# A change to a kernel

A Trainium2 kernel in raw Bass. Each change is traced through the code before it is run; then its result is given, and at the end why.

## The inputs

From the reference program:

~~~python
D_MODEL = 1024
BATCH = 1
SEQ = 512
DEPTH = 1
HEAD_DIM = 64
GRID_W = 64
NA_HEADS = 8
NA_WIN_ROWS = 8
NA_WIN_COLS = 16
DIL_GROUPS = ((128, 1), (512, 4), (2048, 16))
DIL_HEADS_PER_GROUP = 4
N_DIL_GROUPS = len(DIL_GROUPS)
NA_WIDTH = NA_HEADS * HEAD_DIM
DIL_WIDTH = N_DIL_GROUPS * DIL_HEADS_PER_GROUP * HEAD_DIM
DIL_OUT_WIDTH = DIL_HEADS_PER_GROUP * HEAD_DIM
N_BRANCHES = 2
IN_COLS = 3 * (NA_WIDTH + DIL_WIDTH) + N_BRANCHES * D_MODEL
N_EXPERTS = 64
TOP_K = 8
N_EXPERT_GROUPS = 8
TOP_GROUPS = 4
EXPERT_DIM = 256
ROUTED_SCALE = 2.5
EXPERT_BLOCK = 256
ALIBI_MAX = 8.0
EPS = 1e-6
NEG_INF = -1e30
kernel_name = 'hybrid_natten_dilated_moe_encoder'
_drawn_inputs = setup_inputs
def setup_inputs(seed: int = 0) -> dict:
    key = jax.random.key(seed)
    ks = jax.random.split(key, 24)
    D = D_MODEL
    F = EXPERT_DIM
    f32 = jnp.float32
    def nrm(k, shape, fan_in, gain=1.0):
        return jax.random.normal(k, shape, f32) * (gain * fan_in ** -0.5)
    def small(k, shape, s):
        return jax.random.normal(k, shape, f32) * s
    return {
        'x': jax.random.normal(ks[0], (BATCH, SEQ, D), f32),
        'c': jax.random.normal(ks[1], (BATCH, D), f32),
        'w_ada': nrm(ks[2], (DEPTH, D, 6 * D), D, 0.5),
        'b_ada': small(ks[3], (DEPTH, 6 * D), 0.02),
        'g_mix': 1.0 + small(ks[4], (DEPTH, D), 0.05),
        'w_in': nrm(ks[5], (DEPTH, D, IN_COLS), D),
        'b_gate': small(ks[6], (DEPTH, N_BRANCHES * D), 0.02),
        'rpb': small(ks[7], (DEPTH, NA_HEADS, 2 * NA_WIN_ROWS - 1, 2 * NA_WIN_COLS - 1), 0.05),
        'w_pa': nrm(ks[8], (DEPTH, NA_WIDTH, D), NA_WIDTH),
        'w_pb': nrm(ks[9], (DEPTH, DIL_OUT_WIDTH, D), DIL_OUT_WIDTH),
        'w_o': nrm(ks[10], (DEPTH, D, D), D),
        'g_ffn': 1.0 + small(ks[11], (DEPTH, D), 0.05),
        'w_router': nrm(ks[12], (DEPTH, D, N_EXPERTS), D),
        'e_bias': small(ks[13], (DEPTH, N_EXPERTS), 0.01),
        'we_gate': nrm(ks[14], (DEPTH, N_EXPERTS, D, F), D),
        'we_up': nrm(ks[15], (DEPTH, N_EXPERTS, D, F), D),
        'we_down': nrm(ks[16], (DEPTH, N_EXPERTS, F, D), F),
        'ws_gate': nrm(ks[17], (DEPTH, D, F), D),
        'ws_up': nrm(ks[18], (DEPTH, D, F), D),
        'ws_down': nrm(ks[19], (DEPTH, F, D), F),
        'g_final': 1.0 + small(ks[20], (D,), 0.05),
    }
def setup_inputs(seed=0):
    import zlib
    import numpy as np
    out = dict(_drawn_inputs(seed))
    spreads = {}
    factors = {'g_mix': 3.042, 'b_gate': 7.776, 'rpb': 8.0}
    for name, (base, spread) in spreads.items():
        noise = np.random.default_rng([zlib.crc32(name.encode()), seed]).standard_normal(out[name].shape)
        drawn = base * np.exp(spread * noise) if base else spread * noise
        out[name] = __import__('jax').numpy.asarray(drawn.astype(out[name].dtype))
    for name, factor in factors.items():
        out[name] = (out[name] * factor).astype(out[name].dtype)
    return out
~~~

## The kernel

This version passes the check below. Parts that the changes do not touch are left out, as marked.

~~~python
from contextlib import ExitStack
# ... lines 2 to 7 stand in the diff
ALU = mybir.AluOpType
ACT = mybir.ActivationFunctionType
AX = mybir.AxisListType
P = 128
D = 1024
S = 512
NT = S // P
KD = D // P
HD = 64
GRID = 64
ROWS = S // GRID
NAH, WR, WC = 8, 8, 16
NG, GH = 3, 4
RADIUS = 64
DIL = (1, 4, 16)
NE, TOPK, NGRP, TOPG, FE = 64, 8, 8, 4, 256
# ... lines 24 to 26 left out
SCALE = HD ** -0.5
SLOPES = [2.0 ** (-8.0 * (i + 1) / (NG * GH)) for i in range(NG * GH)]
RPBH = (2 * WR - 1) * (2 * WC - 1)
RPBW = 2 * WC - 1
BT = (NAH - 1) * RPBH + (ROWS - 1) * RPBW + 48
RPAD = WC
CW = 256
DIL0 = 3 * NAH * HD
GATE0 = DIL0 + 3 * NG * GH * HD
CHUNKS = ([0, 256, 512, 768] + [DIL0 + CW * i for i in range(6)] + [1024, 1280]
          + [DIL0 + 1536 + CW * i for i in range(3)] + [GATE0 + CW * i for i in range(8)])
N_QK, N_V, N_GATE = 10, 5, 8
QK_UNITS, V_UNITS, GATE_UNITS = 2 * N_QK, 2 * N_V, 2 * N_GATE
VSTAGE = 4
UNITS = QK_UNITS + V_UNITS
WSLOTS = 3
ADA_CHUNKS = 2 * KD
NEAR = [[0, 1], [0, 1, 2], [1, 2, 3], [2, 3]]
# ... lines 45 to 50 left out
HEAD_OF = []
BIAS_OF = []
_h = _b = -1
for _kind, _g, _hh, _t in JOBS:
    if _t in (None, 0):
        _h += 1
    if _kind != "band" or _t == 0:
        _b += 1
    HEAD_OF.append(_h)
    BIAS_OF.append(_b)
# ... lines 61 to 79 stand in the diff
    dil_dram = nc.dram_tensor("dil_dram", [2, S, 264], F32, kind="Internal").ap()
    xn_dram = nc.dram_tensor("xn_dram", [S, D], F32, kind="Internal").ap()
    pair_dram = nc.dram_tensor("pair_dram", [S * TOPK, D], F32, kind="Internal").ap()
    with ExitStack() as ctx:
        def sb(name, shape, dt=F32):
# ... lines 85 to 113 stand in the diff
        prod = [at(B_TMP + 1024 * i, 1024).rearrange("p (n f) -> p n f", n=NT) for i in range(2)]
        merged = at(A_HT, 4096).rearrange("p (k t) -> p k t", k=KD)
        wo = at(B_WO, 8192).rearrange("p (k f) -> p k f", k=KD)
        x2 = at(B_X, 4096).rearrange("p (n d) -> p n d", n=NT)
        xs = at(C_XS, 4096).rearrange("p (n d) -> p n d", n=NT)
        ytmp = [at(B_OGN + 512 * i, 512) for i in range(4)]
        h2T = at(C_H2T, 4096).rearrange("p (k t) -> p k t", k=KD)
        ysh = at(C_YSH, 4096).rearrange("p (n d) -> p n d", n=NT)
        wgu = [at(SLOT[i], 4096).rearrange("p (a k f) -> p a k f", a=2, k=KD) for i in range(4)]
        wd = [at(SLOT[i] + 4096, 2048).rearrange("p (k f) -> p k f", k=2) for i in range(4)]
# ... lines 124 to 148 left out
        modc = sb("modc", [P, 6, KD])
        a1 = sb("a1", [P, KD])
        a2 = sb("a2", [P, KD])
        bg_rows = sb("bg_rows", [16, P])
        bg_half = sb("bg_half", [P, 16])
# ... lines 154 to 168 left out
        dist = [sb(f"dist{g}", [P, 384 if g == 0 else P]) for g in range(NG)]
# ... lines 170 to 178 left out
        before = sb("before", [P, NGRP, NGRP])
# ... lines 180 to 202 left out
        bank = [ctx.enter_context(nc.psum_tensor(f"bank{i}", [P, 512], F32)) for i in range(8)]
        ps_proj, ps_s, ps_t, ps_o = bank[0:2], bank[2:4], bank[4:6], bank[6:8]
# ... lines 205 to 212 left out
        s_w = [sem(f"s_w_{i}") for i in range(WSLOTS)]
# ... lines 214 to 233 left out
        act_c = sem("act_c")
        dve_one = sem("dve_one")
        dve_tab = sem("dve_tab")
        dve_ada = sem("dve_ada")
        dve_rs = sem("dve_rs")
        dve_var = sem("dve_var")
        act_ss = sem("act_ss")
        act_sd = sem("act_sd")
        act_cth = sem("act_cth")
        act_xs = sem("act_xs")
        dve_mod = sem("dve_mod")
        act_bt = sem("act_bt")
# ... lines 246 to 251 stand in the diff
        act_ev = sem("act_ev")
        dve_ev = sem("dve_ev")
        act_gate = sem("act_gate")
        pe_vT = sem("pe_vT")
        act_vout = sem("act_vout")
        dve_vout = sem("dve_vout")
        pe_s = sem("pe_s")
        dve_ttr = sem("dve_ttr")
        act_exp = sem("act_exp")
        pe_t = sem("pe_t")
# ... lines 262 to 313 left out
        def bview(src, off, dims):
            return bass.AP(tensor=src.tensor, offset=src.offset + off, ap=[list(src.ap[0])] + dims)
        def unit_places(u):
            if u < QK_UNITS:
                dst = qkt[:, u, :]
                g = -1 if u < 8 else (u - 8) % 6 // 2
            else:
                dst = vT[u % VSTAGE]
                g = -1 if u < QK_UNITS + 4 else (u - QK_UNITS - 4) // 2
            if g < 0:
                return dst.rearrange("p (t r c) -> p r t c", t=NT, r=ROWS), \
                    (lambda a: a.rearrange("p (r t c) -> p r t c", t=NT, r=ROWS))
# ... lines 326 to 331 stand in the diff
        def _(sp):
            def ada_src(part, k):
                return w_ada[0].rearrange("(p k) n -> p k n", k=KD)[:, k, 2048 * part:2048 * (part + 1)]
            sp.dma_start(c_col[:], c.rearrange("a (p k) -> (a p) k", k=KD)).then_inc(s_small, 16)
            sp.dma_start(bada[:], b_ada[0].rearrange("(s p k) -> p s k", s=6, k=KD)).then_inc(s_small, 16)
            sp.dma_start(gmix[:], g_mix[0].rearrange("(p k) -> p k", k=KD)).then_inc(s_small, 16)
            sp.dma_start(gffn[:], g_ffn[0].rearrange("(p k) -> p k", k=KD)).then_inc(s_small, 16)
            sp.dma_start(x_first, xt).then_inc(s_x, 16)
# ... lines 340 to 366 stand in the diff
                    for r in range(4):
                        sp.dma_start(d2[r], og[2][32 * r:32 * r + 32, :, :]).then_inc(s_dil, 16)
            sp.wait_ge(s_dil, 80)
            sp.wait_ge(pe_pv, NJ)
            for i in range(2):
                sp.dma_start(ogn[1 + i], dil_dram[i].rearrange("(n p) f -> p n f", p=P)).then_inc(s_ogn, 16)
            sp.dma_start(wpa, w_pa[0].rearrange("(k p) f -> p k f", p=P)).then_inc(s_wp, 16)
            sp.dma_start(wpb, w_pb[0].rearrange("(k p) f -> p k f", p=P)).then_inc(s_wp, 16)
            sp.wait_ge(pe_unit, UNITS + GATE_UNITS)
            sp.dma_start(wo, w_o[0].rearrange("(k p) f -> p k f", p=P)).then_inc(s_wo, 16)
            sp.dma_start(x2, xt).then_inc(s_xr, 16)
            def w_expert(e, k, reused):
                gate = we_gate[0, e] if isinstance(e, int) else we_gate[0, bass.ds(e, 1)].rearrange("a d f -> (a d) f")
# ... lines 380 to 383 left out
                sp.dma_start(wgu[k][:, 0], gate.rearrange("(p k) f -> p k f", k=KD)).then_inc(s_wgu[k], 16)
# ... lines 385 to 426 left out
            for n in range(NT):
# ... lines 428 to 430 left out
                src = pair_dram[n * P * TOPK:(n + 1) * P * TOPK, :].rearrange("(p q) d -> p q d", q=TOPK)
                for i in (1, 0):
                    sp.dma_start(pairs[n % PBUF][:, :, 512 * i:512 * i + 512],
                                 src[:, :, 512 * i:512 * i + 512]).then_inc(s_pair[i][n % PBUF], 16)
# ... lines 435 to 439 left out
        def _(pool):
# ... lines 441 to 444 left out
                               pattern=[[-1, P]], channel_multiplier=1).then_inc(pool_c, 1)
            pool.affine_select(out=flip[:], in_=flip[:], compare_op=ALU.not_equal, fill=1.0, base=1 - P,
                               pattern=[[1, P]], channel_multiplier=1).then_inc(pool_c, 1)
            pool.iota(part_i[:, 0:1], pattern=[[0, 1]], base=0, channel_multiplier=1).then_inc(pool_c, 1)
            pool.iota(col_i, pattern=[[1, 384]], base=0, channel_multiplier=0).then_inc(pool_c, 1)
            pool.memset(tri[:], 1.0).then_inc(pool_c, 1)
            pool.memset(before[:], 1.0).then_inc(pool_c, 1)
            pool.wait_ge(pool_c, 8)
            pool.affine_select(out=tri[:], in_=tri[:], compare_op=ALU.is_gt, fill=0.0, base=0,
                               pattern=[[1, P]], channel_multiplier=-1).then_inc(pool_c, 1)
# ... lines 455 to 465 stand in the diff
                done = u
                if u >= 3:
                    pool.wait_ge(dve_ttr, last_of(BIAS_OF, u - 3) + 1)
                if kind == "na":
                    w = 16 * len(NEAR[t])
                    off = RPAD + 16 * NEAR[t][0] - 16 * t + h * RPBH
                    pool.tensor_tensor(bias[u % 3][:, 0:ROWS * w].rearrange("p (j r c) -> p j r c", r=ROWS, c=16),
                                       bview(bt8, off, [[16, w // 16], [RPBW, ROWS], [1, 16]]),
                                       bview(nmask[:, t, :], 0, [[16, w // 16], [0, ROWS], [1, 16]]),
                                       ALU.add).then_inc(pool_bias, 1)
                else:
# ... lines 477 to 482 stand in the diff
            pool.iota(slot_id[:, 1:4, :].rearrange("p b s -> p (b s)"), pattern=[[1, 3 * P]], base=P,
                      channel_multiplier=0, allow_small_or_imprecise_dtypes=True).then_inc(pool_c, 1)
            pool.iota(slot_id[:, 4, :], pattern=[[1, P]], base=0,
                      channel_multiplier=0, allow_small_or_imprecise_dtypes=True).then_inc(pool_c, 1)
            pool.memset(rhs9[:, :, :, 0, 2], 0.0).then_inc(pool_c, 1)
            for n in range(NT):
                pool.iota(rhs9[:, n, :, 0, 0], pattern=[[0, NE]], base=0, channel_multiplier=1,
                          allow_small_or_imprecise_dtypes=True).then_inc(pool_c, 1)
                pool.iota(rhs9[:, n, :, 1, 0], pattern=[[0, NE]], base=0, channel_multiplier=TOPK,
# ... lines 492 to 532 left out
        def _(act):
            act.wait_ge(dve_one, 2)
            act.dma_start(rpb_pad[0:RPAD], zero16[0, :]).then_inc(s_pad, 16)
            act.dma_start(rpb_pad[RPAD + NAH * RPBH:], zero16[0, :]).then_inc(s_pad, 16)
            act.dma_start(rpb_pad[RPAD:RPAD + NAH * RPBH], rpb[0].rearrange("h a b -> (h a b)")).then_inc(s_pad, 16)
            act.wait_ge(s_pad, 48)
            for r in range(ROWS):
                act.dma_start(bt_rev[16 * r:16 * r + 16, :],
                              bass.AP(tensor=rpb_pad.tensor, offset=rpb_pad.offset + RPBW * r,
                                      ap=[[1, 16], [1, BT]])).then_inc(s_btr, 16)
            act.wait_ge(s_small, 64)
            act.activation(c_th[:], c_col[:], ACT.Tanh, scale=0.5).then_inc(act_cth, 1)
            def sum_squares(src, junk, n, done):
# ... lines 546 to 552 stand in the diff
            for n in range(NT):
                act.activation(x_first[:, n, :], x_first[:, n, :], ACT.Copy,
                               scale=rs[:, n:n + 1]).then_inc(act_xs, 1)
# ... lines 556 to 563 stand in the diff
                    act.wait_ge(pe_vT, u - QK_UNITS - VSTAGE + 1)
                dst, of = unit_places(u)
                act.copy(dst, of(ps_proj[0][:, :])).then_inc(act_ev, 1)
            def v_out(f):
                act.wait_ge(pe_vT, f + 1)
                act.copy(vbuf[:, :, P * f:P * f + P],
                         bank[2 + f % 2][:, :].rearrange("p (n f) -> p n f", n=NT)).then_inc(act_vout, 1)
            for u in range(0, UNITS, 2):
                unit_out(u)
                if u == BT_UNIT:
                    for i in range(7):
                        act.wait_ge(pe_bt, i + 1)
                        w = min(512, BT - 512 * i)
                        act.activation(bt8[:, 512 * i:512 * i + w], bank[2 + i % 6][:, 0:w], ACT.Copy,
# ... lines 578 to 592 stand in the diff
                if kind == "group":
                    for q in range(NT):
                        w = slice(P * q, P * q + P)
                        ins = act.activation(prob[i % 2][:, w], sneg[i % 2][:, w], ACT.Exp, scale=-1.0,
                                             bias=og[g][:, q, 256 + h:257 + h],
                                             accum_out=og[g][:, q, 260 + h:261 + h])
                else:
                    w = P * len(NEAR[t])
                    nm = og[0][:, t, 256 + h:257 + h] if kind == "band" else nm_na[:, h, t:t + 1]
                    z = og[0][:, t, 260 + h:261 + h] if kind == "band" else z_na[:, h, t:t + 1]
# ... lines 603 to 611 stand in the diff
                gate_out(gate)
                gate += 1
            for k in range(4):
                act.wait_ge(pe_oT, k + 1)
                src = bank[2 + k][:, :].rearrange("p (t r c) -> p t r c", t=NT, r=ROWS)
                dst = oaT[:, k, :].rearrange("p (r t c) -> p t r c", t=NT, r=ROWS)
                act.copy(dst, src).then_inc(act_oT, 1)
            for n in range(NT):
                act.wait_ge(dve_u, 4 * n + 4)
                sum_squares(x2[:, n, :], xs[:, n, :], n, act_ss)
# ... lines 622 to 624 left out
                act.wait_ge(act_ss, NT + n + 1)
                act.activation(xs[:, n, :], x2[:, n, :], ACT.Copy, scale=rs[:, n:n + 1]).then_inc(act_xs, 1)
            for k in range(0, KD, 2):
                act.wait_ge(pe_h2, k + 1)
                act.activation(h2T[:, k, :], bank[k % 4][:, :], ACT.Identity, bias=modc[:, 3, k:k + 1],
                               scale=a2[:, k:k + 1]).then_inc(act_h2, 1)
            act.wait_ge(pe_rt, 1)
            act.activation(score.rearrange("p n e -> p (n e)"), bank[7][:, 0:NT * NE], ACT.Exp,
                           scale=-1.0).then_inc(act_rt, 1)
            for m in range(2):
                act.wait_ge(pe_sh, 2 * m + 1)
                act.activation(sh_tmp[:, m, :], bank[2 * m][:, :], ACT.Tanh, scale=0.5).then_inc(act_sh, 1)
            def shared_out(u):
                act.wait_ge(pe_sh, 4 + u + 1)
                act.activation(ysh[:, u // 2, 0:512], bank[2 + u % 4][:, :], ACT.Copy, scale=0.5).then_inc(act_ysh, 1)
            def rows_out(n, b):
                act.wait_ge(pe_ht, n + 1)
                for k in range(4):
                    ins = act.activation(hTs[b][:, k, :], bank[0][:, P * k:P * k + P], ACT.Identity,
                                         bias=modc[:, 3, k:k + 1], scale=a2[:, k:k + 1])
                ins.then_inc(act_ht, 1)
            def tanh(n, b):
                act.wait_ge(pe_gu, n + 1)
                act.activation(th[b], bank[2 + b][:, 0:FE], ACT.Tanh, scale=0.5).then_inc(act_th, 1)
            def y_out(n, k, e, scattered):
# ... lines 650 to 653 left out
                act.activation(ysb[k][:, 0:512], bank[4][:, :], ACT.Copy, scale=w).then_inc(act_y, 1)
# ... lines 655 to 690 left out
        def _(dve):
            steps = [0]
            def link(ins):
                steps[0] += 1
                ins.then_inc(dve_c, 1)
                dve.wait_ge(dve_c, steps[0])
# ... lines 697 to 701 left out
            link(dve.tensor_scalar(mtmp, col_f, cl[:, 0:1], -float(P), ALU.subtract, ALU.add))
# ... lines 703 to 732 left out
            def variance(n0, n1, done, v):
                dve.tensor_scalar(var[:, n0:n1], ss[:, n0:n1], 1.0 / D, EPS, ALU.mult, ALU.add).then_inc(done, 1)
                dve.wait_ge(done, v)
# ... lines 736 to 746 left out
            dve.wait_ge(act_ss, NT)
# ... lines 748 to 750 left out
            def accumulate(j):
                k = j % KD
                if j < KD:
                    src = ada_first[k]
                    dve.wait_ge(s_ada0[k], 16)
                else:
                    r = j - KD
                    src = ada_ring[r % 2]
                    dve.wait_ge(s_adar[r % 2], 16 * (r // 2 + 1))
                if k == 0:
                    if j:
                        dve.wait_ge(pe_mod, j // KD)
                    dve.tensor_scalar(acc, src, c_act[:, 0:1], None, ALU.mult).then_inc(dve_ada, 1)
                else:
                    dve.wait_ge(dve_ada, j)
                    dve.scalar_tensor_tensor(out=acc, in0=src, scalar=c_act[:, k:k + 1], in1=acc, op0=ALU.mult,
                                             op1=ALU.add).then_inc(dve_ada, 1)
            for j in range(KD):
                accumulate(j)
            dve.wait_ge(s_small, 64)
            dve.wait_ge(pe_mod, 1)
            link(dve.tensor_tensor(modc[:, 0:2, :], ps_proj[0][:, 0:16].rearrange("p (s k) -> p s k", s=2),
                                   bada[:, 0:2, :], ALU.add))
            dve.scalar_tensor_tensor(out=a1[:], in0=modc[:, 1, :], scalar=1.0, in1=gmix[:], op0=ALU.add,
                                     op1=ALU.mult).then_inc(dve_mod, 1)
# ... lines 776 to 783 stand in the diff
                    dve.wait_ge(pe_vT, u - QK_UNITS - VSTAGE + 1)
                dst, of = unit_places(u)
                dve.tensor_copy(dst, of(ps_proj[1][:, :])).then_inc(dve_ev, 1)
            def v_out(f):
                dve.wait_ge(pe_vT, f + 1)
                dve.tensor_copy(vbuf[:, :, P * f:P * f + P],
                         bank[2 + f % 2][:, :].rearrange("p (n f) -> p n f", n=NT)).then_inc(dve_vout, 1)
            def residual_gate(row, b0, half):
                for i in range(2):
                    o = row[:, 512 * i:512 * i + 512]
# ... lines 794 to 797 left out
            for u in range(1, UNITS, 2):
# ... lines 799 to 801 left out
                for _ in range(2):
                    if j < KD + ADA_CHUNKS:
                        accumulate(j)
                        j += 1
                if u == 9:
# ... lines 807 to 809 left out
                    dve.tensor_tensor(modc[:, 3, :], bank[4][:, 0:KD], bada[:, 3, :], ALU.add).then_inc(dve_mod, 1)
                if u == 17:
                    dve.wait_ge(pe_mod, 3)
                    residual_gate(gt2[:], 6, False)
                    link(dve.tensor_scalar(bg_half[:], bank[4][:, 16:32], 0.5, None, ALU.mult))
                    link(dve.tensor_tensor(modc[:, 4, :], bank[5][:, 0:KD], bada[:, 4, :], ALU.add))
                    dve.scalar_tensor_tensor(out=a2[:], in0=modc[:, 4, :], scalar=1.0, in1=gffn[:], op0=ALU.add,
# ... lines 817 to 819 left out
            def biased_scores(i):
# ... lines 821 to 825 left out
                bt = bias[BIAS_OF[i] % 3]
                pieces = []
                if kind == "group":
                    for q in range(NT):
                        pieces.append((slice(P * q, P * q + P), bt[:, 0:P], og[g][:, q, 256 + h:257 + h]))
                else:
                    w = P * len(NEAR[t])
                    if kind == "band":
                        o = P * (NEAR[t][0] - t + 1)
                        pieces.append((slice(0, w), bt[:, o:o + w], og[0][:, t, 256 + h:257 + h]))
                    else:
                        pieces.append((slice(0, w), bt[:, 0:w], nm_na[:, h, t:t + 1]))
                for w, b, nm in pieces:
                    ins = dve.tensor_tensor_reduce(out=sneg[i % 2][:, w], in0=ps_s[i % 2][:, w], in1=b,
                                                   scale=-SCALE, scalar=3e38, op0=ALU.add, op1=ALU.min,
# ... lines 841 to 849 left out
            def head_out(i):
# ... lines 851 to 855 left out
                src = ps_o[u % 2][:, 0:NT * HD].rearrange("p (n d) -> p n d", n=NT)
                if kind == "na":
                    link(dve.reciprocal(rz_na[:, h, :], z_na[:, h, :]))
                    dve.tensor_tensor(o_na[:, :, HD * h:HD * h + HD], src,
                                      bview(rz_na[:, h, :], 0, [[1, NT], [0, HD]]), ALU.mult).then_inc(dve_o, 1)
                else:
                    dve.tensor_copy(og[g][:, :, HD * h:HD * h + HD], src).then_inc(dve_o, 1)
# ... lines 863 to 870 left out
            nm = [ogn[g][:, :, 256:260] for g in range(NG)]
            zz = [ogn[g][:, :, 260:264] for g in range(NG)]
# ... lines 873 to 875 left out
            for g in range(NG):
                dve.tensor_tensor(lse[:, 4 + g], lse[:, 3], nm[g], ALU.subtract).then_inc(dve_lse, 1)
# ... lines 878 to 883 left out
            for g in range(NG):
# ... lines 885 to 888 left out
                                       bview(lse[:, g], 0, [[GH, NT], [1, GH], [0, HD]]), ALU.mult))
            weighted(prod[0], 0)
            weighted(prod[1], 1)
            link(dve.tensor_tensor(prod[0], prod[0], prod[1], ALU.add))
            weighted(prod[1], 2)
            dve.tensor_tensor(prod[0], prod[0], prod[1], ALU.add).then_inc(dve_ob, 1)
            for k in range(2):
                dve.wait_ge(pe_oT, 4 + k + 1)
                dve.tensor_copy(obT[:, k, :], bank[6 + k][:, :]).then_inc(dve_oT, 1)
            for m in range(KD):
# ... lines 899 to 907 stand in the diff
            dve.wait_ge(s_xr, 16)
            for n in range(NT):
                for i in range(2):
                    u = 2 * n + i
                    dve.wait_ge(pe_wo, u + 1)
                    cut = slice(512 * i, 512 * i + 512)
                    ut = prod[0].rearrange("p n f -> p (n f)")[:, cut]
                    if u >= 2:
                        dve.wait_ge(dve_u, 2 * u - 2)
                    dve.tensor_tensor(ut, bank[4 + u % 4][:, :], gt1[:, cut], ALU.mult).then_inc(dve_u, 1)
                    dve.wait_ge(dve_u, 2 * u + 1)
                    dve.tensor_tensor(x2[:, n, cut], x2[:, n, cut], ut, ALU.add).then_inc(dve_u, 1)
                dve.wait_ge(act_ss, NT + n + 1)
# ... lines 921 to 923 left out
            for k in range(1, KD, 2):
                dve.wait_ge(pe_h2, k + 1)
                dve.tensor_scalar(h2T[:, k, :], bank[k % 4][:, :], a2[:, k:k + 1], modc[:, 3, k:k + 1],
# ... lines 927 to 969 left out
            link(dve.tensor_tensor(wt, wt, rhs9[:, :, :, 2, 0], ALU.subtract))
            link(dve.tensor_copy(rhs9[:, :, :, 2, 1], wt))
            link(dve.tensor_tensor(wt, wt, rhs9[:, :, :, 2, 1], ALU.subtract))
# ... lines 973 to 1039 left out
            def rows_out(n, b):
                dve.wait_ge(pe_ht, n + 1)
                for k in range(4, KD):
                    ins = dve.tensor_scalar(hTs[b][:, k, :], bank[1][:, P * (k - 4):P * (k - 3)], a2[:, k:k + 1],
                                            modc[:, 3, k:k + 1], ALU.mult, ALU.add)
# ... lines 1045 to 1155 left out
        def _(pe):
            def bias_table():
                pe.wait_ge(s_btr, 16 * ROWS)
                for i in range(7):
                    w = min(512, BT - 512 * i)
                    if i == 0:
                        pe.wait_ge(act_hT, 4)
                        pe.wait_ge(dve_hT, 4)
                    if i == 6:
                        pe.wait_ge(act_bt, 1)
                    pe.matmul(bank[2 + i % 6][:, 0:w], flip[:], bt_rev[:, 512 * i:512 * i + w], start=True,
                              stop=True).then_inc(pe_bt, 1)
            pe.wait_ge(pool_c, 4)
            def x_transposes(k):
                for n in range(NT):
                    src = x_first[:, n, :].rearrange("p (f k) -> p k f", k=KD)[:, k, :]
                    mm = pe.transpose(bank[XT_BANK[k]][:, P * n:P * n + P], src, ident[:])
# ... lines 1173 to 1183 left out
            column(ps_proj[0][:, 0:8], 0)
            column(ps_proj[0][:, 8:16], D).then_inc(pe_mod, 1)
            x_transposes(6)
            pe.wait_ge(dve_mod, 1)
            x_transposes(7)
            def free_bank(u):
                if u < 2:
                    return
                if u - 2 >= UNITS:
                    pe.wait_ge(act_gate, u - 2 - UNITS + 1)
                elif u % 2:
# ... lines 1195 to 1204 stand in the diff
                if f >= 2:
                    pe.wait_ge(dve_vout if f % 2 else act_vout, (f - 2) // 2 + 1)
                for n in range(NT):
                    mm = pe.transpose(bank[2 + f % 2][:, P * n:P * n + P], vT[u % VSTAGE][:, P * n:P * n + P],
# ... lines 1209 to 1216 stand in the diff
                    pe.wait_ge(act_bt, 7)
                    for i in range(2):
                        pe.matmul(bank[2 + i][:, :], ones[:], acc[:, 512 * i:512 * i + 512], start=True, stop=True)
                    column(bank[4][:, 0:8], D).then_inc(pe_mod, 1)
                if u == 17:
                    pe.wait_ge(dve_ada, 3 * KD)
                    pe.wait_ge(dve_mod, 2)
                    pe.wait_ge(s_bg, 16)
                    column(bank[5][:, 0:8], 0)
                    pe.transpose(bank[4][:, 16:32], bg_rows[:], ident[0:16, 0:16])
                    for k in range(2):
# ... lines 1228 to 1237 stand in the diff
                    v_transposes(u - QK_UNITS - 1)
# ... lines 1239 to 1255 stand in the diff
                    return qkt[:, h // 2, :], qkt[:, 4 + h // 2, :], HD * (h % 2), HD * h
                n = g * GH + h
                return (qkt[:, 8 + n // 2, :], qkt[:, 14 + n // 2, :], HD * (n % 2), NAH * HD + HD * n)
            def scores(i):
                kind, g, h, t = JOBS[i]
                q, k, p0, _ = heads(kind, g, h)
                q, k = q[p0:p0 + HD, :], k[p0:p0 + HD, :]
                if i >= 2:
                    pe.wait_ge(dve_ttr, i - 1)
                dst = ps_s[i % 2]
                for q_tile in (range(NT) if t is None else [t]):
                    k0, w = (q_tile, 1) if t is None else (NEAR[t][0], len(NEAR[t]))
                    c0 = P * q_tile if t is None else 0
                    mm = pe.matmul(dst[:, c0:c0 + P * w], q[:, P * q_tile:P * q_tile + P],
# ... lines 1270 to 1280 left out
            def values(i):
# ... lines 1282 to 1287 left out
                for q in (range(NT) if t is None else [t]):
                    near = [q] if t is None else NEAR[t]
                    for j, kt in enumerate(near):
                        c0 = P * (q if t is None else j)
                        mm = pe.matmul(ps_o[u % 2][:, HD * q:HD * q + HD], pT[i % 2][:, c0:c0 + P],
                                       vbuf[:, kt, f:f + HD], start=(j == 0), stop=(j == len(near) - 1))
                mm.then_inc(pe_pv, 1)
            pe.wait_ge(act_vout, V_UNITS // 2)
            pe.wait_ge(dve_vout, V_UNITS // 2)
            pe.wait_ge(dve_mod, 3)
            for i in range(NJ + 2):
                if i < NJ:
                    scores(i)
                    gate_products(FILL * (i + 1))
                if 1 <= i <= NJ:
# ... lines 1303 to 1309 stand in the diff
                    mm = pe.transpose(bank[2 + k][:, P * t:P * t + P], o_na[:, t, P * k:P * k + P], ident[:])
                mm.then_inc(pe_oT, 1)
            pe.wait_ge(dve_ob, 1)
            for k in range(2):
                for n in range(NT):
                    mm = pe.transpose(bank[6 + k][:, P * n:P * n + P], prod[0][:, n, P * k:P * k + P], ident[:])
                mm.then_inc(pe_oT, 1)
            pe.wait_ge(act_gate, GATE_UNITS)
            pe.wait_ge(act_oT, 4)
            pe.wait_ge(dve_oT, 2)
            pe.wait_ge(s_wp, 32)
            for m in range(KD):
                if m >= 2:
                    pe.wait_ge(dve_m, 3 * (m - 2) + 2)
                for k in range(4):
                    pe.matmul(ps_proj[m % 2][:, :], wpa[:, k, P * m:P * m + P], oaT[:, k, :], start=(k == 0),
                              stop=(k == 3))
                for k in range(2):
                    mm = pe.matmul(ps_s[m % 2][:, :], wpb[:, k, P * m:P * m + P], obT[:, k, :], start=(k == 0),
# ... lines 1329 to 1341 left out
            for k in range(KD):
                if k >= 4:
                    pe.wait_ge(dve_h2 if k % 2 else act_h2, (k - 4) // 2 + 1)
                for n in range(NT):
                    src = xs[:, n, :].rearrange("p (f k) -> p k f", k=KD)[:, k, :]
                    mm = pe.transpose(bank[k % 4][:, P * n:P * n + P], src, ident[:])
# ... lines 1348 to 1411 left out
            def rows(n, b, gathered):
# ... lines 1413 to 1416 left out
                for k in range(KD):
                    src = xg[b].rearrange("p (f k) -> p k f", k=KD)[:, k, :]
                    mm = pe.transpose(bank[k // 4][:, P * (k % 4):P * (k % 4) + P], src, ident[:])
# ... lines 1420 to 1431 left out
            def act_transposes(n, b):
                pe.wait_ge(dve_act, n + 1)
                for j in range(2):
                    src = act_t[b].rearrange("p (f k) -> p k f", k=2)[:, j, :]
                    mm = pe.transpose(bank[7][:, P * j:P * j + P], src, ident[:])
# ... lines 1437 to 1516 left out
_INS = ["x", "c", "w_ada", "b_ada", "g_mix", "w_in", "b_gate", "rpb", "w_pa", "w_pb", "w_o", "g_ffn", "w_router",
# ... lines 1518 to 1532 left out
~~~

## The check

Each version is built for the chip and then run in the instruction-level simulator with its race detector on. The run must end, and the outputs must be finite and agree with the reference within bounds. A version can fail by a data race, a semaphore race, a deadlock, NaN or inf, wrong values, a read of memory that it has not written, or a refusal by the build. The simulator fills memory that was never written with NaN and refuses most reads of bytes that still belong to an earlier tile. The race detector takes semaphore waits and drains, with what follows from them, as order. Queue order serves between TensorE's matmuls and transposes, except in the row-tile case below; on another engine it does not order a compute instruction's write after an earlier compute instruction's read, whatever the distance. It also counts as data races, when nothing orders them, two engines on one PSUM bank and 32-partition quadrant, reads included; two matmuls from different row tiles of one tiling mode into one bank and quadrant; and two Pool instructions in which different Q7 cores both read or both write the same 16 partitions, the cores being counted from each operand's start partition. A wait on an engine's compute instruction covers its earlier compute instructions. Most reads of SBUF or PSUM bytes last written under another tensor's name are refused, padding included.

## Change 1, to the kernel above

~~~diff
--- before.py
+++ after.py
@@ -2,6 +2,7 @@
 import concourse.bass as bass
 from concourse import mybir
 F32 = mybir.dt.float32
+F32R = mybir.dt.float32r
 BF16 = mybir.dt.bfloat16
 I32 = mybir.dt.int32
 U32 = mybir.dt.uint32
@@ -61,19 +62,21 @@
 N_HEADS, N_BIAS = _h + 1, _b + 1
 def last_of(table, value):
     return max(i for i, x in enumerate(table) if x == value)
-A_QKT, A_V, A_HT, A_W, A_BT, A_JOB, A_GATE, A_O = 0, 10240, 15360, 19456, 25600, 29120, 33344, 41536
+A_QKT, A_V, A_HT, A_W, A_BT, A_JOB, A_GATE, A_LO = 0, 10240, 15360, 19456, 25600, 29120, 33344, 39488
+A_ONA, A_GATE2, A_OG = 4096, 6144, 43584
 A_END = 46784
-B_WPA, B_OAT, B_OGN, B_TMP, B_WO, B_X = 0, 6144, 10240, 12352, 19456, 27648
+B_WPA, B_WPB, B_OAT, B_OGN, B_TMP, B_WO, B_X = 0, 8192, 39488, 10240, 12352, 19456, 27648
 SLOT = [0, 12288, 18432, 6144]
 SLOT_WORDS = 6144
 C_XS, C_H2T, C_YSH, C_WR = 33344, 37440, 41536, 45632
 C_Y, C_OH, C_AT, C_ACT, C_XG, C_HTS = 24576, 26624, 27136, 31744, 33344, 35392
 XT_BANK = [2, 3, 4, 5, 6, 7, 1, 0]
+DIL_UNIT = 37
 BT_UNIT = 4
 PBUF = 3
 OVF = 2
 AHEAD = 4
-FILL = 2
+FILL = 7
 def build(nc, x, c, w_ada, b_ada, g_mix, w_in, b_gate, rpb, w_pa, w_pb, w_o, g_ffn, w_router, e_bias,
           we_gate, we_up, we_down, ws_gate, ws_up, ws_down, g_final, out):
     rpb_pad = nc.dram_tensor("rpb_pad", [2 * RPAD + NAH * RPBH], F32, kind="Internal").ap()
@@ -85,29 +88,37 @@
             return ctx.enter_context(nc.sbuf_tensor(name, shape, dt))
         def sem(name):
             return ctx.enter_context(nc.semaphore(name))
+        arena_at = (nc.sbuf_base + 31) // 32 * 32
         arena = sb("arena", [P, A_END])
+        def rounded(name, off, n):
+            return nc.alloc_sbuf_tensor_at(name, [P, n], F32R, offset=arena_at + 4 * off)[:]
         def at(off, n):
             return arena[:, off:off + n]
-        ada_first = [at(2048 * k, 2048) for k in range(7)] + [at(A_GATE + 4096, 2048)]
-        ada_ring = [at(A_GATE + 4096, 2048), at(A_GATE + 6144, 2048)]
-        x_first = at(A_GATE, 4096).rearrange("p (n d) -> p n d", n=NT)
+        ada_first = [at(2048 * k, 2048) for k in range(8)]
+        ada_ring = [at(A_V + 2048 * i, 2048) for i in range(2)]
+        x_junk = [at(A_BT + 1024 * n if n < 3 else A_OG, 1024) for n in range(NT)]
+        x_first = at(A_GATE + 2048, 4096).rearrange("p (n d) -> p n d", n=NT)
         acc = at(A_JOB, 2048)
-        bt_rev = at(A_O, BT)
+        bt_rev = at(A_JOB + 2048, BT)
         qkt = at(A_QKT, 10240).rearrange("p (m t) -> p m t", m=20)
         vbuf = at(A_V, 5120).rearrange("p (n f) -> p n f", n=NT)
-        hT = at(A_HT, 4096).rearrange("p (k t) -> p k t", k=KD)
+        h_hi = rounded("h_hi", A_HT, 4096).rearrange("p (k t) -> p k t", k=KD)
+        h_full = at(A_LO, 4096).rearrange("p (k t) -> p k t", k=KD)
+        h_lo = rounded("h_lo", A_LO, 4096).rearrange("p (k t) -> p k t", k=KD)
         vT = [at(A_GATE + 512 * i, 512) for i in range(VSTAGE)]
-        wbuf = [at(A_W + 2048 * i, 2048).rearrange("p (k f) -> p k f", k=KD) for i in range(WSLOTS)]
+        w_full = [at(A_W + 2048 * i, 1024) for i in range(WSLOTS)]
+        w_lo = [rounded(f"w_lo_{i}", A_W + 2048 * i, 1024) for i in range(WSLOTS)]
+        w_hi = [rounded(f"w_hi_{i}", A_W + 2048 * i + 1024, 1024) for i in range(WSLOTS)]
         bt8 = at(A_BT, BT)
         bias = [at(A_JOB + 384 * i, 384) for i in range(3)]
         sneg = [at(A_JOB + 1152 + 512 * i, 512) for i in range(2)]
         prob = [at(A_JOB + 2176 + 512 * i, 512) for i in range(2)]
         pT = [at(A_JOB + 3200 + 512 * i, 512) for i in range(2)]
-        gates = at(A_GATE, 8192).rearrange("p (m t) -> p m t", m=16)
-        o_na = at(A_O, 2048).rearrange("p (n f) -> p n f", n=NT)
-        og = [at(A_O + 2048 + 1056 * g, 1056).rearrange("p (n f) -> p n f", n=NT) for g in range(NG)]
+        gates = [at(A_GATE + 512 * m if m < 12 else A_GATE2 + 512 * (m - 12), 512) for m in range(16)]
+        o_na = at(A_ONA, 2048).rearrange("p (n f) -> p n f", n=NT)
+        og = [at(A_OG + 1056 * g, 1056).rearrange("p (n f) -> p n f", n=NT) for g in range(NG)]
         wpa = at(B_WPA, 4096).rearrange("p (k f) -> p k f", k=4)
-        wpb = at(B_WPA + 4096, 2048).rearrange("p (k f) -> p k f", k=2)
+        wpb = at(B_WPB, 2048).rearrange("p (k f) -> p k f", k=2)
         oaT = at(B_OAT, 2048).rearrange("p (k t) -> p k t", k=4)
         obT = at(B_OAT + 2048, 1024).rearrange("p (k t) -> p k t", k=2)
         ogn = [og[0]] + [at(B_OGN + 1056 * i, 1056).rearrange("p (n f) -> p n f", n=NT) for i in range(2)]
@@ -246,6 +257,10 @@
         pe_bt = sem("pe_bt")
         pe_mod = sem("pe_mod")
         pe_xT = sem("pe_xT")
+        pool_hlo = sem("pool_hlo")
+        dve_hfull = sem("dve_hfull")
+        act_whi = sem("act_whi")
+        pool_wlo = sem("pool_wlo")
         act_hT = sem("act_hT")
         dve_hT = sem("dve_hT")
         pe_unit = sem("pe_unit")
@@ -326,6 +341,8 @@
             if g == 0:
                 return dst, lambda a: a
             return dst.rearrange("p (r u) -> p u r", r=DIL[g]), lambda a: a.rearrange("p (u r) -> p u r", r=DIL[g])
+        def gates_by(step):
+            return UNITS + FILL * (step + 3) // (3 * KD) + 1
         xt = x[0].rearrange("(n p) d -> p n d", p=P)
         NJ = len(JOBS)
         @block.sync
@@ -340,27 +357,28 @@
             for k in range(KD):
                 sp.dma_start(ada_first[k], ada_src(0, k)).then_inc(s_ada0[k], 16)
             sp.dma_start(bg_rows[:], b_gate[0].rearrange("(m p) -> m p", p=P)).then_inc(s_bg, 16)
-            def w_chunk(i):
-                if i >= WSLOTS:
-                    sp.wait_ge(pe_unit, 2 * (i - WSLOTS + 1))
-                src = w_in[0].rearrange("(p k) n -> p k n", k=KD)[:, :, CHUNKS[i]:CHUNKS[i] + CW]
-                sp.dma_start(wbuf[i % WSLOTS], src).then_inc(s_w[i % WSLOTS], 16)
+            def w_unit(u):
+                if u >= WSLOTS:
+                    sp.wait_ge(pe_unit, u - WSLOTS + 1)
+                c0 = CHUNKS[u // 2] + P * (u % 2)
+                sp.dma_start(w_full[u % WSLOTS].rearrange("p (k f) -> p k f", k=KD),
+                             w_in[0].rearrange("(p k) n -> p k n", k=KD)[:, :, c0:c0 + P]).then_inc(s_w[u % WSLOTS], 16)
             def ada_chunk(j):
                 if j != 1:
                     sp.wait_ge(dve_ada, KD if j == 0 else KD + j - 1)
                 sp.dma_start(ada_ring[j % 2], ada_src(1 + j // KD, j % KD)).then_inc(s_adar[j % 2], 16)
-            for i in range(WSLOTS):
-                w_chunk(i)
+            for u in range(WSLOTS):
+                w_unit(u)
             ada_chunk(0)
             ada_chunk(1)
             sp.dma_start(gt1[:], b_ada[0, 2 * D:3 * D].partition_broadcast(P)).then_inc(s_rows, 16)
             sp.dma_start(gt2[:], b_ada[0, 5 * D:6 * D].partition_broadcast(P)).then_inc(s_rows, 16)
             sp.dma_start(ebias[:], e_bias[0].partition_broadcast(P)).then_inc(s_rows, 16)
-            for i in range(WSLOTS, len(CHUNKS)):
-                w_chunk(i)
-                for j in range(2 * (i - WSLOTS + 1), min(2 * (i - WSLOTS + 2), ADA_CHUNKS)):
-                    ada_chunk(j)
-                if i == 18:
+            for u in range(WSLOTS, UNITS + GATE_UNITS):
+                w_unit(u)
+                if 2 <= u - WSLOTS + 2 < ADA_CHUNKS:
+                    ada_chunk(u - WSLOTS + 2)
+                if u == DIL_UNIT:
                     sp.wait_ge(dve_o, 2 * GH)
                     sp.dma_start(dil_dram[0].rearrange("(p r) f -> p r f", r=4), og[1]).then_inc(s_dil, 16)
                     d2 = dil_dram[1].rearrange("(u t r) f -> r u t f", t=NT, r=4)
@@ -455,11 +473,22 @@
             pool.affine_select(out=before[:], in_=before[:], compare_op=ALU.is_gt, fill=0.0, base=0,
                                pattern=[[1, NGRP], [-1, NGRP]], channel_multiplier=0).then_inc(pool_c, 1)
             pool.memset(onesb[:], 1.0).then_inc(pool_c, 1)
+            def lo_part(lo, full, hi, ready, n, done):
+                pool.wait_ge(ready, n)
+                pool.tensor_tensor(lo, full, hi.bitcast(F32), ALU.subtract).then_inc(done, 1)
+            for k in range(0, KD, 2):
+                lo_part(h_lo[:, k, :], h_full[:, k, :], h_hi[:, k, :], act_hT, k // 2 + 1, pool_hlo)
+            for u in range(UNITS):
+                lo_part(w_lo[u % WSLOTS], w_full[u % WSLOTS], w_hi[u % WSLOTS], act_whi, u + 1, pool_wlo)
+            lo_done = UNITS
             done = -1
             pool.wait_ge(dve_tab, 4)
             pool.wait_ge(act_bt, 7)
             pool.wait_ge(pe_mod, 3)
             for j, (kind, g, h, t) in enumerate(JOBS):
+                while lo_done < min(gates_by(j), UNITS + GATE_UNITS):
+                    lo_part(w_lo[lo_done % WSLOTS], w_full[lo_done % WSLOTS], w_hi[lo_done % WSLOTS], act_whi, lo_done + 1, pool_wlo)
+                    lo_done += 1
                 u = BIAS_OF[j]
                 if u == done:
                     continue
@@ -477,6 +506,9 @@
                     w = 384 if kind == "band" else P
                     pool.tensor_scalar(bias[u % 3][:, 0:w], dist[g][:, 0:w], -SLOPES[g * GH + h] / SCALE, None,
                                        ALU.mult).then_inc(pool_bias, 1)
+            while lo_done < UNITS + GATE_UNITS:
+                lo_part(w_lo[lo_done % WSLOTS], w_full[lo_done % WSLOTS], w_hi[lo_done % WSLOTS], act_whi, lo_done + 1, pool_wlo)
+                lo_done += 1
             pool.wait_ge(dve_ob, 1)
             pool.iota(slot_id[:, 0, :], pattern=[[1, P]], base=4 * P,
                       channel_multiplier=0, allow_small_or_imprecise_dtypes=True).then_inc(pool_c, 1)
@@ -546,7 +578,7 @@
                 act.activation(junk, src, ACT.Square, accum_out=ss[:, n:n + 1]).then_inc(done, 1)
             act.wait_ge(s_x, 16)
             for n in range(NT):
-                sum_squares(x_first[:, n, :], at(A_HT + 1024 * n, 1024), n, act_ss)
+                sum_squares(x_first[:, n, :], x_junk[n], n, act_ss)
             act.wait_ge(dve_var, 1)
             act.activation(rt[:], var[:], ACT.Sqrt).then_inc(act_sd, 1)
             act.wait_ge(dve_rs, 1)
@@ -556,8 +588,15 @@
             act.wait_ge(dve_mod, 1)
             for k in range(0, KD, 2):
                 act.wait_ge(pe_xT, k + 1)
-                act.activation(hT[:, k, :], bank[XT_BANK[k]][:, :], ACT.Identity, bias=modc[:, 0, k:k + 1],
-                               scale=a1[:, k:k + 1]).then_inc(act_hT, 1)
+                act.activation(h_full[:, k, :], bank[XT_BANK[k]][:, :], ACT.Identity, bias=modc[:, 0, k:k + 1],
+                               scale=a1[:, k:k + 1]).then_inc(act_c, 1)
+                act.wait_ge(act_c, k // 2 + 1)
+                act.copy(h_hi[:, k, :], h_full[:, k, :]).then_inc(act_hT, 1)
+            def hi_part(u):
+                act.wait_ge(s_w[u % WSLOTS], 16 * (u // WSLOTS + 1))
+                act.copy(w_hi[u % WSLOTS], w_full[u % WSLOTS]).then_inc(act_whi, 1)
+            for u in range(WSLOTS):
+                hi_part(u)
             def unit_out(u):
                 act.wait_ge(pe_unit, u + 1)
                 if u >= QK_UNITS + VSTAGE:
@@ -578,15 +617,21 @@
                                        scale=1.0 / SCALE).then_inc(act_bt, 1)
                 if u >= QK_UNITS + 2:
                     v_out(u - QK_UNITS - 2)
+                hi_part(u + WSLOTS)
+                if u < UNITS - 2:
+                    hi_part(u + WSLOTS + 1)
             v_out(V_UNITS - 2)
             def gate_out(m):
                 act.wait_ge(pe_unit, UNITS + m + 1)
                 if m == 0:
                     act.wait_ge(dve_mod, 3)
-                act.activation(gates[:, m, :], ps_proj[m % 2][:, :], ACT.Tanh, bias=bg_half[:, m:m + 1],
+                act.activation(gates[m], ps_proj[m % 2][:, :], ACT.Tanh, bias=bg_half[:, m:m + 1],
                                scale=0.5).then_inc(act_gate, 1)
-            gate = 0
+            gate, hi_done = 0, UNITS + 2
             for i, (kind, g, h, t) in enumerate(JOBS):
+                while hi_done < min(gates_by(i), UNITS + GATE_UNITS):
+                    hi_part(hi_done)
+                    hi_done += 1
                 act.wait_ge(dve_ttr, i + 1)
                 if i >= 2:
                     act.wait_ge(pe_t, i - 1)
@@ -603,9 +648,11 @@
                     ins = act.activation(prob[i % 2][:, 0:w], sneg[i % 2][:, 0:w], ACT.Exp, scale=-1.0,
                                          bias=nm, accum_out=z)
                 ins.then_inc(act_exp, 1)
-                while gate < GATE_UNITS - 2 and 8 * (gate + 1) <= FILL * i:
+                while gate < GATE_UNITS - 2 and 3 * KD * (gate + 1) <= FILL * i:
                     gate_out(gate)
                     gate += 1
+            for u in range(hi_done, UNITS + GATE_UNITS):
+                hi_part(u)
             act.wait_ge(dve_lse, NG)
             act.activation(lse[:, 0:3], lse[:, 4:7], ACT.Exp).then_inc(act_lse, 1)
             while gate < GATE_UNITS:
@@ -776,8 +823,13 @@
             dve.wait_ge(dve_mod, 1)
             for k in range(1, KD, 2):
                 dve.wait_ge(pe_xT, k + 1)
-                dve.tensor_scalar(hT[:, k, :], bank[XT_BANK[k]][:, :], a1[:, k:k + 1], modc[:, 0, k:k + 1],
-                                  ALU.mult, ALU.add).then_inc(dve_hT, 1)
+                dve.tensor_scalar(h_full[:, k, :], bank[XT_BANK[k]][:, :], a1[:, k:k + 1], modc[:, 0, k:k + 1],
+                                  ALU.mult, ALU.add).then_inc(dve_hfull, 1)
+            for k in range(1, KD, 2):
+                dve.wait_ge(dve_hfull, k // 2 + 1)
+                link(dve.tensor_copy(h_hi[:, k, :], h_full[:, k, :]))
+                dve.tensor_tensor(h_lo[:, k, :], h_full[:, k, :], h_hi[:, k, :].bitcast(F32),
+                                  ALU.subtract).then_inc(dve_hT, 1)
             def unit_out(u):
                 dve.wait_ge(pe_unit, u + 1)
                 if u >= QK_UNITS + VSTAGE:
@@ -899,9 +951,9 @@
                 dve.wait_ge(pe_y, m + 1)
                 dve.wait_ge(act_gate, GATE_UNITS)
                 t1, t2 = ytmp[2 * (m % 2)], ytmp[2 * (m % 2) + 1]
-                dve.scalar_tensor_tensor(out=t1, in0=gates[:, m, :], scalar=1.0, in1=ps_proj[m % 2][:, :],
+                dve.scalar_tensor_tensor(out=t1, in0=gates[m], scalar=1.0, in1=ps_proj[m % 2][:, :],
                                          op0=ALU.add, op1=ALU.mult).then_inc(dve_m, 1)
-                dve.scalar_tensor_tensor(out=t2, in0=gates[:, KD + m, :], scalar=1.0, in1=ps_s[m % 2][:, :],
+                dve.scalar_tensor_tensor(out=t2, in0=gates[KD + m], scalar=1.0, in1=ps_s[m % 2][:, :],
                                          op0=ALU.add, op1=ALU.mult).then_inc(dve_m, 1)
                 dve.wait_ge(dve_m, 3 * m + 2)
                 dve.tensor_tensor(merged[:, m, :], t1, t2, ALU.add).then_inc(dve_m, 1)
@@ -1195,10 +1247,13 @@
                     pe.wait_ge(dve_ev, (u - 2) // 2 + 1)
                 else:
                     pe.wait_ge(act_ev, (u - 2) // 2 + 1)
-            def chunk(i):
-                pe.wait_ge(s_w[i % WSLOTS], 16 * (i // WSLOTS + 1))
-            pe.wait_ge(act_hT, 4)
-            pe.wait_ge(dve_hT, 4)
+            def product(u, i):
+                k = i // 3
+                w, h = [(w_hi, h_hi), (w_hi, h_lo), (w_lo, h_hi)][i % 3]
+                mm = pe.matmul(ps_proj[u % 2][:, :], w[u % WSLOTS][:, P * k:P * k + P],
+                               h[:, k, :], start=(i == 0), stop=(i == 3 * KD - 1))
+                if i == 3 * KD - 1:
+                    mm.then_inc(pe_unit, 1)
             def v_transposes(f):
                 u = QK_UNITS + f
                 pe.wait_ge(dve_ev if u % 2 else act_ev, u // 2 + 1)
@@ -1209,8 +1264,7 @@
                                       ident[:])
                 mm.then_inc(pe_vT, 1)
             for u in range(UNITS):
-                if u % 2 == 0:
-                    chunk(u // 2)
+                pe.wait_ge(pool_wlo, u + 1)
                 free_bank(u)
                 if u == 9:
                     pe.wait_ge(dve_ada, 2 * KD)
@@ -1228,10 +1282,13 @@
                         mm = pe.matmul(bank[6 + k][:, :], ones[:], acc[:, D + 512 * k:D + 512 * k + 512], start=True,
                                        stop=True)
                     mm.then_inc(pe_mod, 1)
-                for k in range(KD):
-                    mm = pe.matmul(ps_proj[u % 2][:, :], wbuf[u // 2 % WSLOTS][:, k, P * (u % 2):P * (u % 2) + P],
-                                   hT[:, k, :], start=(k == 0), stop=(k == KD - 1))
-                mm.then_inc(pe_unit, 1)
+                for i in range(3 * KD):
+                    if u == 0 and i == 0:
+                        pe.wait_ge(dve_hfull, 4)
+                    if u == 0 and i % 3 == 0:
+                        k = i // 3
+                        pe.wait_ge(dve_hT if k % 2 else pool_hlo, k // 2 + 1)
+                    product(u, i)
                 if u == BT_UNIT:
                     bias_table()
                 if u >= QK_UNITS + 1:
@@ -1239,17 +1296,12 @@
             v_transposes(V_UNITS - 1)
             gate_mm = [0]
             def gate_products(upto):
-                while gate_mm[0] < upto:
-                    m, k = gate_mm[0] // KD, gate_mm[0] % KD
-                    i = N_QK + N_V + m // 2
-                    if k == 0:
-                        if m % 2 == 0:
-                            chunk(i)
+                while gate_mm[0] < min(upto, 3 * KD * GATE_UNITS):
+                    m, i = gate_mm[0] // (3 * KD), gate_mm[0] % (3 * KD)
+                    if i == 0:
+                        pe.wait_ge(pool_wlo, UNITS + m + 1)
                         free_bank(UNITS + m)
-                    mm = pe.matmul(ps_proj[m % 2][:, :], wbuf[i % WSLOTS][:, k, P * (m % 2):P * (m % 2) + P],
-                                   hT[:, k, :], start=(k == 0), stop=(k == KD - 1))
-                    if k == KD - 1:
-                        mm.then_inc(pe_unit, 1)
+                    product(UNITS + m, i)
                     gate_mm[0] += 1
             def heads(kind, g, h):
                 if kind == "na":
@@ -1303,7 +1355,7 @@
                     transposes(i - 1)
                 if i >= 2:
                     values(i - 2)
-            gate_products(KD * GATE_UNITS)
+            gate_products(3 * KD * GATE_UNITS)
             pe.wait_ge(dve_o, N_HEADS)
             for k in range(4):
                 for t in range(NT):
~~~

### Trace

1. Hunks in order.
   - Header: `F32R`; new offsets `A_LO`, `A_ONA`, `A_GATE2`, `A_OG`, `B_WPB`, `B_OAT`; `DIL_UNIT = 37`, `FILL = 7`.
   - Views: `rounded` tensors lie over the arena (`h_hi`, `h_lo`, `w_lo`, `w_hi`). `ada_first`, `ada_ring`, `x_junk`, `x_first`, `bt_rev`, `gates`, `o_na`, `og`, `wpb` and `oaT` are placed.
   - Semaphores: `pool_hlo`, `dve_hfull`, `act_whi`, `pool_wlo`; helper `gates_by`.
   - SP: loads 46 units instead of 23 chunks. Pool: `lo_part`. ACT: `h_full`/`h_hi`, `hi_part`, new gate pacing. DVE: `h_full`/`h_hi`/`h_lo`. PE: 24 matmuls per unit, banks 0 and 1.

2. Arena words early on. `ada_first` is 0..16384 and `h_hi` 15360..19456. The `w` slots are 19456..25600, `x_junk` 25600..28672 and 43584..44608, `acc` 29120..31168. `bt_rev` is 31168..34688 (BT = 3255 + 217 + 48 = 3520), `x_first` 35392..39488, `h_full` 39488..43584, and `og` ends at 46752, under `A_END` 46784.
   - `h_hi` k = 0, 1 covers `ada_first[7]`. ACT and DVE write only after `dve_mod` 1, which follows all eight accumulates.
   - `ada_ring[0]`, `[1]` equal `ada_first[5]`, `[6]`. `ada_chunk(0)` waits `dve_ada` 8, and chunk 1 is issued after that wait.

3. Does `bt_rev` collide with `vT` (33344..35392)? They overlap up to 34688. `vT[0]` is written by ACT at u=20 after `pe_unit` 21; PE read `bt_rev` after unit 4, and a wait on a PE instruction covers earlier ones. Ordered. `vbuf` over `ada_ring` is written after `pe_vT`, behind PE's `dve_ada, 3 * KD` at u=17.

4. The same bytes under two names: `w_full` (arena) and `w_lo`. DMA writes arena; ACT reads `w_full` into `w_hi` after `s_w`. Pool waits `act_whi` u+1, reads `w_full` and `w_hi`, and writes `w_lo` in place, element on element. PE reads `w_lo` after `pool_wlo`. The next DMA into the slot waits `pe_unit, u - WSLOTS + 1`: for u=3 that is 1, unit 0 finished. So every read finds bytes last written under its own name. The unit's `s_w` value is 16*(u//3+1), and the next increment depends on the previous being consumed.

5. `h`, even k: ACT writes `h_full`, waits `act_c` k//2+1, copies to `h_hi`; Pool waits `act_hT` and writes `h_lo`. Odd k: `dve_hfull`, a linked copy, then the subtraction with `dve_hT`. Does `act_c` already carry counts? ACT lines before this point are all printed and none increments it. Later ACT lines, such as 655 to 690, are left out, so a later use cannot be settled here.

6. The removed PE waits `act_hT, 4` and `dve_hT, 4` protected banks 0 and 1 as well. Unit 0 writes bank 0, which DVE reads for k=7 (`XT_BANK[7] = 0`); `pe.wait_ge(dve_hfull, 4)` stands before i=0. Bank 1 was read by ACT for k=6; unit 0 waits `pool_hlo` 4, which follows `act_hT` 4. In unit 0, each k waits `dve_hT` or `pool_hlo` before its first matmul, so `h_lo` and `h_hi` exist. `bias_table` keeps both waits for banks 2 to 7.

7. Operands: the matmuls take F32R on both sides and write 512 fp32 columns, one bank. Pool touches SBUF only, as the Trainium skill requires of GpSimd. The rounded values are written by ACT, DVE and Pool with F32R outputs. Start and stop flags sit on i=0 and i=23; interleaved groups use other banks. Three products leave out only lo times lo, a tiny term.

8. Unit pipeline. ACT does `hi_part` 0, 1, 2; at u=0 units 3 and 4; at u=26 units 29 and 30; at u=28 unit 31 only. That matches `hi_done = UNITS + 2` = 32. `hi_part(u + 4)` needs unit u+1 finished, and PE needs for it only `pool_wlo` u+2, already supplied, and `dve_ev`. PE's `v_transposes` for even f ≥ 2 wants `act_vout` from ACT iteration u-1, whose earlier `hi_part(u+1)` needs only unit u-2. No cycle.

9. SP with the ada ring: at u, `ada_chunk(u-1)` waits `dve_ada` 8+u-2. For u=3 that is 9, from DVE after unit 1; for u=16 it is 22, chunk 13, after unit 13. The units needed are loaded earlier. Chunk 15 goes out at u=16, so PE's wait for 24 at u=17 can be met.

10. Gate pacing. PE iteration i reaches gate m ≤ (7i+6)//24. Pool at j = i-2 has supplied m ≤ 7(i+1)//24, which is enough. ACT reaches the start of job i-2 after job i-3, whose needs (`dve_ttr` i-2) PE has already passed. `hi_part` for gate g at job i needs gate g-3, PE step 24(g-2) ≤ 7i-27, done by iteration i-4. `free_bank` for gate m needs gate m-2 evacuated, due by ACT job i-2. At i=49 gate 15 is split (7*52 = 364 ≥ 360); it needs gate 12, step 312, at iteration 44. Closed.

11. Could `DIL_UNIT` stall SP? After unit 37 SP waits `dve_o` 8. The groups' eight heads finish near iteration 9, at gate step 70, while gate 8 (unit 38) starts at step 192. `s_dil` totals 16 + 64 = 80.

12. `o_na` (4096..6144) takes `qkt` units 8..11, queries of groups 0 and 1; `gates` 12..15 take units 12..15. Is a band query still needed when `o_na` is written? The job order is in left-out lines 45 to 50. The `dve_o, 2 * GH` wait puts groups 1 and 2 first, but the order of band and na is not printed. With na last, the first `o_na` write follows PE's last band score through `pe_pv`. Gates 14 and 15, over group 0's keys, are written only after the job loop.

13. Late overlays. `wpb` 8192..10240 is loaded after `pe_pv` NJ. `oaT` and `obT` cover `h_lo`: ACT and DVE write after `pe_oT`, behind all gate products. `merged` covers `h_hi` after `pe_y`. `gates` end at 8192, clear of `wpb`. `SLOT[3]` now holds gates 12..15 and `wpb`; its loads already had to follow DVE's use of `ytmp` in the same loop and PE's use of `obT`, though the waiting lines are left out.

14. Weighing: no printed line shows a fault. The riskiest new access is Pool's in-place `w_lo` over `w_full`, closed by `lo_part`'s `act_whi` wait and SP's `pe_unit` wait. The unseen job order and later `act_c` use are the residual doubts. The forecast is a pass.

Verdict before the run: it passes the check (chance of passing: 77 in 100).

### Result

The version passed the check.

## Why change 1 passed

A near version deadlocked:

~~~text
DeadlockException: Deadlock detected!
simulate(): machine quiescent with 17 timeline(s) still parked — deadlock:
  core 0 I-1275: parked on SemWait { wait: SyncWait { sync_type: semaphore, id: 185, ant_name: Some("dve_ttr"), wait_mode: sem_ge_imm, wait_value: Some(56), wait_reg: None }, receive_overhead_ns: 4 }
  core 0 I-205: parked on SemWait { wait: SyncWait { sync_type: semaphore, id: 189, ant_name: Some("pe_pv"), wait_mode: sem_ge_imm, wait_value: Some(56), wait_reg: None }, receive_overhead_ns: 0 }
[cut]
~~~

From that version to this one:

~~~diff
--- before.py
+++ after.py
@@ -1297,5 +1297,5 @@
             gate_mm = [0]
             def gate_products(upto):
-                while gate_mm[0] < upto:
+                while gate_mm[0] < min(upto, 3 * KD * GATE_UNITS):
                     m, i = gate_mm[0] // (3 * KD), gate_mm[0] % (3 * KD)
                     if i == 0:
~~~

The weakest place is the end of the gate schedule. PE calls `gate_products(FILL * (i + 1))` in every job, and `FILL` rose from 2 to 7 while a gate grew to 24 matmuls, so the 16 gates hold 3 * 8 * 16 = 384 steps. The near run's `pe_pv` wait of 56 matches `sp.wait_ge(pe_pv, NJ)`, so NJ is likely 56. The earlier kernel asked for at most 2 * 56 = 112 of 128 steps and needed no cap; here 7 * 55 = 385 at i=54 passes 384.

Without the cap, step 384 gives m=16, i=0, and PE waits for `pool_wlo` at `UNITS + m + 1` = 47. Pool's loops stop at `UNITS + GATE_UNITS` = 46. PE therefore sticks after `scores(54)`, `dve_ttr` stops at 55, and the message's wait for 56 fits `act.wait_ge(dve_ttr, i + 1)` at i=55. PE's own wait is in the cut part, so that link is likely. `min(upto, 3 * KD * GATE_UNITS)` ends the loop at 384; ACT and Pool have the same end in `min(gates_by(i), UNITS + GATE_UNITS)`. The rule comes from the code: a `wait_ge` above the highest count that its semaphore reaches never ends.

The trace in hindsight. The forecast was right. Step 8's "only" is too strong: in `bias_table`, after unit 4, PE also waits for `s_btr`, `act_hT`, `dve_hT` and `act_bt`, and before units 9 and 17 for `dve_ada`, and for `act_bt` or `dve_mod` and `s_bg`; none of these needs `hi_part(u + 4)`, so its finding of no cycle stands. Step 10 decided the pacing, and its recount holds: gate 15 is split at job 49, and gate 12 ends at step 312, inside iteration 44's limit of 315. It did not run the end: (7 * 54 + 6) // 24 = 16, one past the last gate, held off by the `min` in `gate_products`, which no step names. Step 14 put the risk in Pool's in-place `w_lo`, not there. Step 5's doubt on later `act_c` use and steps 11 to 13, which lean on the unseen job order or unseen waits, are settled for the simulator by the pass; a chip is not run.

To carry over. When a change raises a per-iteration quota such as `FILL` and the work behind it, multiply the quota by the iteration count and check that the consumer's loop stops at the total its producers signal.
